# A change to a kernel

A Trainium2 kernel in raw Bass. Each change is traced through the code before it is run; then its result is given, and at the end why.

## The inputs

From the reference program:

~~~python
D_MODEL = 1024
BATCH = 1
SEQ = 256
DEPTH = 2
N_HEADS_MLA = 8
MLA_QK_NOPE = 64
MLA_QK_ROPE = 32
MLA_V = 64
MLA_Q_RANK = 768
MLA_KV_RANK = 256
MLA_QK = MLA_QK_NOPE + MLA_QK_ROPE
N_HEADS_SB = 8
SB_HEAD = 64
N_HEADS_MOBA = 8
MOBA_HEAD = 64
MOBA_BLOCK = 256
MOBA_TOPK = 3
MOBA_Q_CHUNK = 32
Q_BLOCK = 128
ROPE_THETA = 500000.0
PARTIAL_ROPE_DIM = MOBA_HEAD // 4
D_FF = 4 * D_MODEL
N_BRANCH = 3
EPS = 1e-6
NEG_INF = -1e30
W_MLA = N_HEADS_MLA * MLA_V
W_SB = N_HEADS_SB * SB_HEAD
W_MOBA = N_HEADS_MOBA * MOBA_HEAD
IN_SPLITS = (MLA_Q_RANK, MLA_KV_RANK, MLA_QK_ROPE, 3 * W_SB, 3 * W_MOBA, N_BRANCH * D_MODEL)
D_IN = sum(IN_SPLITS)
SPLIT_POINTS = [int(v) for v in np.cumsum(IN_SPLITS)[:-1]]
N_A_LAYERS = DEPTH // 2
N_B_LAYERS = DEPTH - N_A_LAYERS
N_DENSE = (DEPTH + 1) // 2
N_MOE = DEPTH // 2
ROPE_THETA_2 = 10000.0
LN_EPS = 1e-5
DN_ALPHA = (2.0 * DEPTH) ** 0.25
DN_BETA = (8.0 * DEPTH) ** -0.25
RET_HEADS = 4
RET_DK = D_MODEL // RET_HEADS
NSA_HEADS = 16
def setup_inputs(seed=0):
    out = dict(first_inputs(seed))
    for name, value in second_inputs(seed + 1).items():
        if name != "x":
            out[name + "_2"] = value
    return out
def setup_inputs(seed=0):
    import zlib
    import numpy as np
    out = dict(_drawn_inputs(seed))
    spreads = {}
    factors = {'norm1_g': 3.93,
     'q_norm_g': 8.0,
     'kv_norm_g': 8.0,
     'ret_gn_g_2': 17.796,
     'cmp_k_pe_2': 8.0,
     'cmp_k_w1_2': 2.858,
     'cmp_v_pe_2': 3.748}
    for name, (base, spread) in spreads.items():
        noise = np.random.default_rng([zlib.crc32(name.encode()), seed]).standard_normal(out[name].shape)
        drawn = base * np.exp(spread * noise) if base else spread * noise
        out[name] = __import__('jax').numpy.asarray(drawn.astype(out[name].dtype))
    for name, factor in factors.items():
        out[name] = (out[name] * factor).astype(out[name].dtype)
    return out
~~~

## The kernel

This version passes the check below. Parts that the changes do not touch are left out, as marked.

~~~python
from contextlib import ExitStack
import numpy as np
import concourse.bass as bass
from concourse import mybir
F32 = mybir.dt.float32
F32R = mybir.dt.float32r
BF16 = mybir.dt.bfloat16
I32 = mybir.dt.int32
ALU = mybir.AluOpType
ACT = mybir.ActivationFunctionType
AX = mybir.AxisListType.X
P = 128
S = 256
NT = S // P
D = 1024
DEPTH = 2
RING = 4
LEAD = 3
EXPERT_RING = 12
UROWS = 2
UCOLS = 512
USIZE = UROWS * UCOLS
KB = D // P
HD = 64
NH = 8
# ... lines 26 to 34 left out
RET_H, RET_DK, RET_DV = 4, 256, 512
NSA_H, NSA_G = 16, 4
CMP_LEN, CMP_STRIDE, N_CMP, CMP_HID = 32, 16, 15, 256
D_FF2, N_EXP, D_FFE = 2816, 8, 3584
RELU2, SWIGLU, EXPERT = (512, 4, 1, 2), (256, 4, 2, 2), (512, 8, 1, 1)
# ... lines 40 to 47 stand in the diff
        chunks += [(l, "a", i * 512, 3 * D + i * 512) for i in range(4)]
        after += [base + 4 + 3 * i for i in range(24)]
        own += [True] * 24
        rest = [(l, "b", 2 * D + i * 512, 5 * D + i * 512) for i in range(2)]
        if l + 1 < DEPTH:
            rest += [(l + 1, "b", i * 512, i * 512) for i in range(4)]
        chunks += rest
        after += [base + ATT_UNITS + 8 * n + 6 + 2 * i for n in range(len(rest)) for i in range(4)]
        own += [False] * (4 * len(rest))
# ... lines 57 to 63 stand in the diff
FIRST_EXPERT_RAW = FIRST_EXPERT_UNIT + len(RAW_MODS)
def mods_through(unit):
    return sum(MOD_AFTER[m] <= unit for m in RAW_MODS)
def mods_after(unit):
# ... lines 68 to 81 stand in the diff
    tok = np.arange(S, dtype=f)
    def table(freqs, fn):
        ang = tok[:, None] * freqs[None, :]
        return fn(ang).astype(f).reshape(NT, P, -1).transpose(1, 0, 2).reshape(P, -1)
# ... lines 86 to 90 left out
    parts = {
        "ident": p == q, "minus_from": np.where(p >= q, -1.0, 0.0), "minus": -np.ones((P, P)), "ones": np.ones((P, P)), "earlier": p < q,
        "causal": np.concatenate([np.zeros((P, P)), np.where(q <= p, 0.0, NEG)], 1),
        "iota": np.broadcast_to(q, (P, P)),
# ... lines 95 to 104 left out
    const = np.concatenate([np.asarray(parts[n], f) for n, _ in CONST_WIDTHS], axis=1)
# ... lines 106 to 113 left out
    def at(self, name, more=0):
        v = self.n.get(name, 0) + more
        for reg, stride in self.loops:
            if stride.get(name):
                v = reg * stride[name] + v
        return v
    def add(self, name, k=1):
        self.n[name] = self.n.get(name, 0) + k
# ... lines 122 to 151 left out
class Silent:
    def _nothing(self, *a, **k):
        return self
    wait_ge = sem_inc = then_inc = drain = matmul = transpose = activation = dma_start = _nothing
# ... lines 156 to 159 left out
    before, loops = dict(c.n), c.loops
# ... lines 161 to 173 left out
def program(nc, a, consts, decays, out):
    ctx = ExitStack()
    with ctx:
        def sb(name, shape, dt=F32):
            return ctx.enter_context(nc.sbuf_tensor(name, shape, dt))
        def sem(name):
            return ctx.enter_context(nc.semaphore(name))
        raw = sb("raw", [P, RING, USIZE])
        whi = sb("whi", [P, RING, USIZE], F32R)
        wlo = sb("wlo", [P, RING, USIZE], F32R)
        const = sb("const", [P, NCONST])
        x = sb("x", [P, NT, D])
        work = sb("work", [P, NT, D])
# ... lines 187 to 190 left out
        c_col = sb("c_col", [P, KB])
        mod_a = sb("mod_a", [P, 3 * D])
        mod_b = sb("mod_b", [P, 3 * D])
        gain_a = sb("gain_a", [P, D])
        gain_b = sb("gain_b", [P, D])
        att = sb("att", [P, 6144])
        rope_tab = sb("rope_tab", [P, NT, 2 * (16 + 8)])
        st = sb("st", [P, 160])
        nmax = sb("nmax", [P, 32])
        rsum = sb("rsum", [P, 32])
        ident16 = sb("ident16", [P, P], BF16)
        masks16 = sb("masks16", [P, 3 * P], BF16)
        causal16, strict16 = masks16[:, P:3 * P], masks16[:, 0:2 * P]
# ... lines 204 to 206 left out
        ps = ctx.enter_context(nc.psum_tensor("ps", [P, 8, 512], F32))
        with ExitStack() as attentions:
            proj = attentions.enter_context(nc.sbuf_tensor("proj", [P, NT, 2560], F32))
            qT = attentions.enter_context(nc.sbuf_tensor("qT", [P, NH, S], F32))
            kT = attentions.enter_context(nc.sbuf_tensor("kT", [P, NH, S], F32))
            mod_sum = attentions.enter_context(nc.sbuf_tensor("mod_sum", [P, 2, 512], F32))
# ... lines 213 to 220 left out
        def k_(name):
            return const[:, CONST_AT[name][0]:CONST_AT[name][1]]
        ident = k_("ident")
# ... lines 224 to 236 left out
        job_dve = sem("job_dve")
        src_ready = sem("src_ready")
        vec_ready = sem("vec_ready")
        act_ready = sem("act_ready")
# ... lines 241 to 246 left out
        comb_free = sem("comb_free")
        gain_a_ready, gain_b_ready = sem("gain_a_ready"), sem("gain_b_ready")
        gain_a_used, gain_b_used = sem("gain_a_used"), sem("gain_b_used")
        bias_ready = [sem(f"bias_ready{i}") for i in range(4)]
        bias_used = [sem(f"bias_used{i}") for i in range(4)]
        mod_used, mod_summed = sem("mod_used"), sem("mod_summed")
        ada_ready = sem("ada_ready")
        key_ready = sem("key_ready")
# ... lines 255 to 266 stand in the diff
        side_p = [att[:, i * 1024:(i + 1) * 1024] for i in range(2)]
        side_pT = [att[:, 3072 + g * 1024:4096 + g * 1024] for g in range(3)]
        side_out = att[:, 0:1024].rearrange("p (t n) -> p t n", t=NT)
        stick_p = [att[:, g * 1024:(g + 1) * 1024] for g in range(3)]
        stick_lb = att[:, 3072:4096]
        stick_keep = [att[:, 4096:5120], att[:, 5120:6144], att[:, 5120:6144]]
        stick_out = att[:, 3072:4096].rearrange("p (t n) -> p t n", t=NT)
        scores_at = ps[:, 4:6, :].rearrange("p b n -> p (b n)")
        q_up = mod_a[:, 0:1536].rearrange("p (t n) -> p t n", t=NT)
        k_cat = work[:, :, 0:768]
        act_tmp = att[:, 0:1024].rearrange("p (t n) -> p t n", t=NT)
        hidden = att[:, 1024:2048].rearrange("p (t n) -> p t n", t=NT)
# ... lines 279 to 288 left out
        CW = NSA_G * N_CMP
# ... lines 290 to 305 left out
        CH = NH * N_CMP
# ... lines 307 to 310 left out
        NSA_GROUPS = [(s, kind, t, h0, n) for s in range(2) for kind in range(2) for t, h0, n in HEAD_GROUPS]
# ... lines 312 to 326 left out
        def pe_program(pe, c):
            def clear(e):
                e.wait_ge(t_lo, c.at("t", 2))
                e.wait_ge(job_act, c.at("job_a", 1))
                e.wait_ge(job_dve, c.at("job_d", 1))
# ... lines 332 to 337 left out
            def unit(e, lhs, tiles, k0, banks, width, first, last, blocks=UROWS, at=0):
                slot, _ = c.slot()
# ... lines 340 to 347 left out
                for t in range(tiles):
                    for j in range(blocks):
                        w = slice(j * USIZE // blocks, j * USIZE // blocks + width)
                        mm = e.matmul(ps[0:lhs[2], banks[t], at:at + width], lhs[0][:, k0 + j, t * P:t * P + lhs[2]],
                                      wlo[:, slot, w], start=False, stop=last and j == blocks - 1)
                mm.then_inc(unit_used, 1)
# ... lines 354 to 356 left out
            def half_unit(e, lhs, t, ahead, k0, bank, width, first, last, blocks=UROWS, at=0):
                slot, _ = c.slot(ahead)
# ... lines 359 to 365 left out
                for j in range(blocks):
                    w = slice(j * USIZE // blocks, j * USIZE // blocks + width)
                    mm = e.matmul(ps[:, bank, at:at + width], lhs[0][:, k0 + j, t * P:(t + 1) * P], wlo[:, slot, w],
                                  start=False, stop=last and j == blocks - 1)
                return mm
            def by_tile(e, lhs, group, between={}, tell=False):
                for t in range(NT):
                    for i, (k0, banks, width, first, last, blocks, at) in enumerate(group):
                        for piece in between.get((t, i), ()):
                            piece(e)
                        mm = half_unit(e, lhs, t, i if t == 0 else 0, k0, banks[t], width, first, last, blocks, at)
                        if t == 0:
                            if last and tell:
                                mm.then_inc(tile_used, 1)
                            continue
                        mm.then_inc(unit_used, 1)
# ... lines 382 to 453 left out
            def side_turn(e, src, blocks):
                e.wait_ge(job_act, c.at("job_a", 1))
                e.wait_ge(job_dve, c.at("job_d", 1))
                turn(e, src, blocks)
            def sum_modulation(e):
                n = c.n.get("mod", 0)
                e.wait_ge(t_lo, c.at("t", 2))
                e.wait_ge(job_dve, c.at("job_d", 1))
                e.wait_ge(mod_used, 4 * n + 4)
                e.matmul(ps[:, 7, :], k_("ones"), mod_sum[:, n % 2, :], start=True, stop=True).then_inc(mod_summed, 1)
                c.add("mod")
                c.add("job_d")
# ... lines 466 to 476 left out
            def side_scores(g, paired):
                t, h0, n = HEAD_GROUPS[g]
                per, w = 512 // (P * (t + 1)), P * (t + 1)
                def piece(e):
# ... lines 481 to 495 left out
                    mm.then_inc(score_ready, 1)
# ... lines 497 to 509 left out
            def side_outputs(v, paired):
                def piece(e):
                    e.wait_ge(job_act, c.at("job_a", 1))
                    e.wait_ge(job_dve, c.at("job_d", 1))
# ... lines 514 to 520 left out
                    mm.then_inc(pv_ready, 1)
# ... lines 522 to 527 left out
            def stick_scores(g):
                def piece(e):
# ... lines 530 to 532 left out
                    else:
                        e.wait_ge(job_act, c.at("job_a", 1))
                        e.wait_ge(job_dve, c.at("job_d", 1))
# ... lines 536 to 548 left out
                    mm.then_inc(score_ready, 1)
                return piece
            def stick_sums(g):
                def piece(e):
# ... lines 553 to 561 left out
                    mm.then_inc(score_ready, 1)
# ... lines 563 to 744 left out
                def at(w, *pieces):
                    c.weave.setdefault(base + SIDE + w, []).extend(pieces)
# ... lines 747 to 837 left out
            def retention(e):
# ... lines 839 to 859 left out
                for h in range(RET_H):
                    for b in range(2):
                        mm = e.matmul(ps[:, 0, h * P:(h + 1) * P], kT[:, 2 * h + b, P:S],
                                      qT[:, 2 * h + b, P:S], start=b == 0, stop=b == 1)
                mm.then_inc(score_ready, 1)
# ... lines 865 to 893 left out
            def sparse_attention(e):
# ... lines 895 to 930 left out
                def keys(e, bank):
                    for b in range(2):
                        mm = e.matmul(ps[:, bank, 0:CW], cmp_w2_twice[:, b * P:(b + 1) * P], cmp_hidT[:, b, :],
                                      start=b == 0, stop=b == 1)
                    return mm
                def values(e, bank):
                    for s in range(2):
                        for b in range(2):
                            mm = e.matmul(ps[0:CH, bank, s * HD:(s + 1) * HD], cmp_hid_heads[:, b, s * CH:(s + 1) * CH],
# ... lines 940 to 950 left out
            def experts(e):
# ... lines 952 to 955 left out
                def fill(e, bank):
                    n = 0
                    for b in range(KB):
                        for part, r in ((xh, router_h), (xh, router_l), (xl, router_h)):
                            mm = e.matmul(ps[0:N_EXP, bank, 0:S], r[:, b, :], part[:, b, :],
# ... lines 961 to 979 left out
                def gather(b):
                    def columns(half, part):
                        def fill(e, bank):
                            for j in range(4):
                                k = half * 4 + j
                                for t in range(NT):
                                    mm = e.matmul(ps[:, bank, j * P:(j + 1) * P], part[:, t, k * P:(k + 1) * P],
# ... lines 987 to 993 left out
                def scatter(b):
                    def part(t, n):
                        def piece(e):
# ... lines 997 to 999 left out
                            e.wait_ge(comb_free, c.at("comb", 1))
# ... lines 1001 to 1007 left out
                def one_expert(e, b, last=False):
# ... lines 1009 to 1015 left out
                    else:
# ... lines 1017 to 1020 left out
                        e.sem_inc(pe_tick, 1)
# ... lines 1022 to 1028 left out
                def one_round(e, r):
# ... lines 1030 to 1043 left out
                    one_expert(e, 0)
                    one_expert(e, 1, last=True)
                    for piece in scatter(1):
                        piece(e)
                loop(e, c, n_rounds, one_round)
# ... lines 1049 to 1056 stand in the diff
            swiglu_dense(pe)
            sparse_attention(pe)
            experts(pe)
        def act_program(act, c):
            def split(e, ahead):
                slot, _ = c.slot(ahead)
                at, turn_ = c.raw_slot(ahead)
                src, ready = raw[:, at, :], raw_ready[at]
                if c.expert_slot(ahead):
                    at, turn_ = c.expert_slot(ahead)
                    src, ready = expert_raw[at], expert_ready[at]
                e.wait_ge(ready, turn_ * 16 + 16)
                e.wait_ge(unit_used, c.at("unit", ahead + 1))
                e.activation(whi[:, slot, :], src, ACT.Copy).then_inc(split_hi, 1)
            def pass_units(e, n, pieces={}, first=0):
# ... lines 1072 to 1078 left out
            def chunk(e, rows, read=None, pieces={}):
# ... lines 1080 to 1082 left out
                if read is None:
                    e.wait_ge(evac_dve, c.at("chunk", 2))
                    e.sem_inc(evac_act, 1)
# ... lines 1086 to 1134 left out
            def root(e, n):
                vec(e)
                e.activation(st[:, 8:8 + n], st[:, 0:n], ACT.Sqrt).then_inc(act_ready, 1)
            def root_of_squares(e, sources):
                for i, v in enumerate(sources):
                    if i:
                        e.drain()
                    if i == 0 or len(sources) == NT:
                        vec(e)
                    e.activation(att[:, 5120:5120 + v.shape[-1]], v, ACT.Square, accum_out=st[:, i:i + 1])
                e.drain()
                for i in range(0, len(sources), NT):
                    r = e.activation(st[:, 8 + i:8 + i + NT], st[:, i:i + NT], ACT.Sqrt, bias=k_("eps"),
                                     scale=1.0 / sources[i].shape[-1])
                r.then_inc(act_ready, 1)
            def ready_root(e):
                e.activation(st[:, 30:31], k_("eps"), ACT.Sqrt)
            def half_square(e, t, n):
                e.drain()
                e.activation(att[:, 5120:5632], x[:, t, n * 512:(n + 1) * 512], ACT.Square,
                             accum_out=st[:, 2 * n + t:2 * n + t + 1])
# ... lines 1156 to 1158 left out
            def tile_root(e, t):
# ... lines 1160 to 1162 left out
                e.activation(st[:, 8 + t:9 + t], st[:, 2 + t:3 + t], ACT.Sqrt, bias=st[:, 26 + t:27 + t],
                             scale=1.0 / D).then_inc(act_ready, 1)
            def nothing_to_read(e, chunks=1):
                c.add("chunk", chunks)
                e.drain().then_inc(evac_act, chunks)
# ... lines 1168 to 1181 left out
            def layer_norm_roots(e, units):
                pass_units(e, 1)
                ready_root(e)
                for t in range(NT):
                    vec(e)
                    e.activation(st[:, 8 + t:9 + t], st[:, t:t + 1], ACT.Sqrt).then_inc(act_ready, 1)
# ... lines 1188 to 1195 left out
            def side_exponentials(g, scale, paired):
                t, h0, n = HEAD_GROUPS[g]
                w = P * (t + 1)
                def piece(e):
                    c.add("score")
                    vec(e)
                    for place_, j in enumerate(bank_order(n) if paired else range(n)):
                        at, span = t * NH + h0, slice(place_ * w, (place_ + 1) * w)
                        ex = e.activation(side_p[g % 2][:, span], scores_at[:, span], ACT.Exp, scale=scale,
                                          bias=nmax[:, at + place_:at + place_ + 1], accum_out=rsum[:, at + j:at + j + 1])
# ... lines 1206 to 1210 left out
            def stick_soft(g):
                def piece(e):
# ... lines 1213 to 1216 left out
                    e.drain().then_inc(act_ready, 1)
                    e.activation(soft, soft, ACT.Exp, scale=-1.0)
                    e.drain()
                    e.activation(soft, soft, ACT.Ln, bias=1.0).then_inc(act_ready, 1)
# ... lines 1221 to 1232 left out
            def own_attention(e):
# ... lines 1234 to 1236 left out
                e.activation(cmp_p, cmp_p, ACT.Exp).then_inc(act_ready, 1)
                def exponentials(i):
# ... lines 1239 to 1242 left out
                    for place_, h in enumerate(bank_order(n)):
                        span = slice(place_ * w, (place_ + 1) * w)
                        ex = e.activation(own_p[i % 2][:, span], sc[:, span], ACT.Exp, scale=0.125,
                                          bias=nmax[:, at + place_:at + place_ + 1], accum_out=rsum[:, at + h:at + h + 1])
# ... lines 1247 to 1286 left out
            def layer(e, l):
                base = c.n.get("unit", 0)
                def at(w, *pieces):
                    c.weave.setdefault(base + SIDE + w, []).extend(pieces)
                def lat_squares(first, width, at_):
                    def piece(e):
                        if at_ == 0:
                            vec(e)
                        for t in range(NT):
                            e.drain()
                            e.activation(att[:, 5120:5120 + width], proj[:, t, first:first + width], ACT.Square,
                                         accum_out=st[:, at_ + t:at_ + t + 1])
                        e.drain()
                        r = e.activation(st[:, 8 + at_:10 + at_], st[:, at_:at_ + 2], ACT.Sqrt, bias=k_("eps"), scale=1.0 / width)
                        if at_:
                            r.then_inc(act_ready, 1)
# ... lines 1303 to 1388 left out
            def sparse_attention(e):
# ... lines 1390 to 1399 left out
                for w in range(2):
                    vec(e)
                    e.activation(flat_h[w], flat[w], ACT.Copy).then_inc(act_ready, 1)
# ... lines 1403 to 1420 left out
            def experts(e):
                turn_second(e)
                vec(e)
                e.activation(router_h, router, ACT.Copy).then_inc(act_ready, 1)
                vec(e)
                e.activation(xth, x[:, :, :], ACT.Copy).then_inc(act_ready, 1)
# ... lines 1427 to 1429 left out
                e.activation(rt[:, 0:16], rt[:, 0:16], ACT.Exp).then_inc(act_ready, 1)
# ... lines 1431 to 1446 left out
                def one_round(e, r):
# ... lines 1448 to 1456 left out
                    one_expert(e, 1, last=True)
                    output(e)
                loop(e, c, n_rounds, one_round)
            act.wait_ge(c_ready, 16)
# ... lines 1461 to 1470 stand in the diff
            mlp(act, yh, D_FF2, SWIGLU, lambda e: layer_norm_roots(e, 2))
            sparse_attention(act)
            experts(act)
            act.wait_ge(vec_ready_last, 1)
            act.activation(st[:, 8:10], st[:, 0:2], ACT.Sqrt).then_inc(last_root, 1)
# ... lines 1476 to 1479 left out
        def gather_jobs(plain, b):
            out_ = []
            for half in range(2):
                for part in range(2):
                    out_.append(plain(gathered[b][part][:, half * 4:half * 4 + 4, :],
# ... lines 1485 to 1498 left out
        def dve_program(dve, c):
            def split(e, ahead):
                slot, _ = c.slot(ahead)
                src = expert_raw[c.expert_slot(ahead)[0]] if c.expert_slot(ahead) else raw[:, c.raw_slot(ahead)[0], :]
                e.wait_ge(split_hi, c.at("unit", ahead + 1))
                e.tensor_tensor(wlo[:, slot, :], src, whi[:, slot, :].bitcast(F32),
                                ALU.subtract).then_inc(split_lo, 1)
                if not c.loops and e is not SILENT:
                    for m in mods_after(c.n.get("unit", 0) + ahead):
                        add_modulation(e, m)
            def add_modulation(e, m):
                n, total = m // 4, mod_sum[:, m // 4 % 2, :]
                if MOD_OWN[m]:
                    w = ada_raw[:, :].rearrange("p (j n) -> p j n", j=UROWS)
                    e.wait_ge(ada_ready, OWN_MODS.index(m) * 16 + 16)
                else:
                    r = RAW_OF_MOD[m]
                    w = raw[:, r % RING, :].rearrange("p (j n) -> p j n", j=UROWS)
                    e.wait_ge(raw_ready[r % RING], r // RING * 16 + 16)
                for j in range(UROWS):
                    k = m % 4 * UROWS + j
                    if k == 0:
                        if n > 1:
                            e.wait_ge(mod_summed, n - 1)
                        last = e.tensor_scalar(total, w[:, j, :], c_col[:, k:k + 1], None, ALU.mult)
                    else:
                        e.drain()
                        last = e.scalar_tensor_tensor(total, w[:, j, :], c_col[:, k:k + 1], total, ALU.mult, ALU.add)
                last.then_inc(mod_used, 1)
            def take_modulation(e):
                n = c.n.get("mod", 0)
                l, name, to, _ = MOD_CHUNKS[n]
                buf = {"a": mod_a, "b": mod_b}[name]
                e.wait_ge(bias_ready[2 * (name == "b") + (to >= 2 * D)], 16 * (l + 1))
                e.wait_ge(mod_summed, n + 1)
                e.tensor_tensor(buf[:, to:to + 512], ps[:, 7, :], buf[:, to:to + 512], ALU.add).then_inc(job_dve, 1)
                c.add("mod")
# ... lines 1536 to 1543 left out
            def chunk(e, rows, read=None, pieces=()):
# ... lines 1545 to 1547 left out
                if read is None:
                    e.wait_ge(evac_act, c.at("chunk", 2))
                    e.sem_inc(evac_dve, 1)
# ... lines 1551 to 1584 left out
            def jobs(e, copies):
                for copy in copies:
# ... lines 1587 to 1590 left out
                    if side == 1:
                        e.wait_ge(job_ready, c.at("job"))
                        copy(e, 7).then_inc(job_dve, 1)
            def plain(dst, src):
                return lambda e, bank: e.tensor_copy(dst, src(bank))
            def to_act(e):
                e.drain().then_inc(vec_ready, 1)
            def from_act(e):
                c.add("act")
                e.wait_ge(act_ready, c.at("act"))
            def to_pe(e):
                e.drain().then_inc(src_ready, 1)
# ... lines 1603 to 1605 left out
            def inverse_root(e, n):
                from_act(e)
                e.reciprocal(st[:, 16:16 + n], st[:, 8:8 + n])
                e.drain()
            def take_gain(e, which, loads=1):
                name, ready = (("ga", gain_a_ready), ("gb", gain_b_ready))[which]
                c.add(name, loads)
                e.wait_ge(ready, c.at(name) * 16)
            def scale_gain(e, mod):
                take_gain(e, 0)
                e.drain()
                e.scalar_tensor_tensor(mod[:, D:2 * D], mod[:, D:2 * D], 1.0, gain_a[:, :], ALU.add, ALU.mult)
                e.drain().then_inc(gain_a_used, 1)
            def scaled_half(e, mod, t, n):
                w = slice(n * 512, (n + 1) * 512)
                e.tensor_tensor(work[:, t, w], x[:, t, w], mod[:, D + n * 512:D + (n + 1) * 512], ALU.mult)
# ... lines 1622 to 1625 left out
            def shifted_tile(e, mod, t):
                e.scalar_tensor_tensor(work[:, t, :], work[:, t, :], st[:, 16 + t:17 + t], mod[:, 0:D], ALU.mult, ALU.add)
                to_pe(e)
# ... lines 1629 to 1746 left out
            def layer(e, l):
                base = c.n.get("unit", 0)
                def at(w, *pieces):
                    c.weave.setdefault(base + SIDE + w, []).extend(pieces)
                def lat_written(e):
                    chunks_read_by_act(e)
                    e.sem_inc(vec_ready, 1)
                def lat_norm(e):
# ... lines 1755 to 1761 left out
                    e.drain().then_inc(gain_b_used, 1)
# ... lines 1763 to 1770 left out
                def rope_tiles(src, heads, half, cos, sin):
# ... lines 1772 to 1775 left out
                    rope(e, src[:, :, :, 0:half], src[:, :, :, half:2 * half],
                         cos.rearrange("p t (o d) -> p t o d", o=1).broadcast_to(shape),
                         sin.rearrange("p t (o d) -> p t o d", o=1).broadcast_to(shape), t1, t2)
                def query_rope(e):
                    rope_tiles(q_up.rearrange("p t (h d) -> p t h d", h=NH)[:, :, :, HD:MLA_QK], NH, 16, cos_mla, sin_mla)
                    to_pe(e)
                def key_rope(e):
                    rope_tiles(mb_qkv[:, :, 0:1024].rearrange("p t (h d) -> p t h d", h=2 * NH), 2 * NH, 8, cos_mb, sin_mb)
                    e.sem_inc(bias_used[0], 1)
                    to_pe(e)
                def merged(e):
                    to_pe(e)
                def gates_used(e):
                    to_pe(e)
                    e.sem_inc(bias_used[2], 1)
                def values_used(e):
                    e.sem_inc(bias_used[3], 1)
# ... lines 1793 to 1798 stand in the diff
                at(-5, shared_key(0))
                at(-4, turned(0))
                at(-3, turned(4))
                at(-1, wide_copies(kT, P, 0))
                at(0, shared_key(1))
                at(1, stick_copy(0))
                at(2, stick_logs(0), take_modulation)
# ... lines 1806 to 1811 left out
                at(12, stick_logs(2), wide_copies(kT, MLA_QK, 0))
# ... lines 1813 to 1892 left out
                def projected(t, n):
# ... lines 1894 to 1898 left out
                    if t:
                        e.sem_inc(evac_dve, 1)
                    if t and n:
                        e.sem_inc(bias_used[1], 1)
# ... lines 1903 to 1909 left out
                def from_mlp(e):
                    def columns(t, n):
# ... lines 1912 to 1915 left out
                        if t and n:
                            e.sem_inc(evac_dve, 1)
# ... lines 1918 to 1930 left out
                    if l + 1 == DEPTH:
                        e.sem_inc(gain_a_used, 1)
# ... lines 1933 to 1952 left out
            def last_layer_norm(e):
# ... lines 1954 to 1966 left out
                e.sem_inc(gain_a_used, 1)
                e.sem_inc(gain_b_used, 1)
            def add_columns(e, t, n, src):
# ... lines 1970 to 1972 left out
                if t and n:
                    e.sem_inc(evac_dve, 1)
# ... lines 1975 to 1987 left out
            def layer_norm_by_tile(e, units, src, done=()):
# ... lines 1989 to 2011 left out
                e.sem_inc(gain_a_used, 1)
                e.sem_inc(gain_b_used, 1)
# ... lines 2014 to 2090 left out
            def sparse_attention(e):
# ... lines 2092 to 2138 left out
                for w in range(2):
# ... lines 2140 to 2144 left out
                    e.sem_inc(evac_dve, 1)
                def values(e, bank):
                    own = const[0:CH, CONST_AT["own_head"][0]:CONST_AT["own_head"][1]]
# ... lines 2148 to 2202 left out
            def own_attention(e):
# ... lines 2204 to 2216 left out
                def output(i):
                    s, kind, t, _, _ = NSA_GROUPS[i]
# ... lines 2219 to 2245 left out
            def experts(e):
# ... lines 2247 to 2259 left out
                for t in range(NT):
                    other = logit[:, t, :].rearrange("p (o f) -> p o f", o=1).broadcast_to([P, N_EXP, N_EXP])
                    own = logit[:, t, :].rearrange("p (e o) -> p e o", o=1).broadcast_to([P, N_EXP, N_EXP])
# ... lines 2263 to 2266 left out
                    e.tensor_tensor(cmp_b[:, t], cmp_b[:, t], k_("lower_index").rearrange("p (e f) -> p e f", e=N_EXP), ALU.mult)
# ... lines 2268 to 2301 left out
                e.sem_inc(rounds_ready, 1)
# ... lines 2303 to 2310 left out
                        e.tensor_scalar(onehot[b][:, t, :], k_("iota"), now[b][:, t:t + 1], now[b][:, 2 + t:3 + t],
                                        ALU.is_equal, ALU.mult)
# ... lines 2313 to 2318 left out
                def add_output(b):
                    def part(t, n):
                        def piece(e):
# ... lines 2322 to 2324 left out
                            e.scalar_tensor_tensor(x[:, t, w], ps[:, 4 + n, :], now[b][:, 4 + t:5 + t], x[:, t, w],
                                                   ALU.mult, ALU.add).then_inc(comb_free, 1)
# ... lines 2327 to 2342 left out
                def one_round(e, r):
# ... lines 2344 to 2355 left out
                    one_expert(e, N_EXP - 1, 1, last=True)
                    output(e)
                    for piece in add_output(1):
                        piece(e)
                    e.drain()
                    e.tensor_scalar(place[:, :, 0:N_EXP], place[:, :, 0:N_EXP], -float(CAP), None, ALU.add)
# ... lines 2362 to 2375 stand in the diff
            inv = const[:, CONST_AT["inv_mla"][0]:CONST_AT["inv_mb"][1]]
            for t in range(NT):
                dve.tensor_scalar(angle[:, 0, t, :], inv, posf[:, t:t + 1], None, ALU.mult)
            dve.drain()
# ... lines 2380 to 2383 left out
            flat_turns = [turns[:, w].rearrange("p t n -> p (t n)") for w in range(2)]
# ... lines 2385 to 2397 left out
            dve.tensor_scalar(st[:, 32:128], st[:, 32:128], float(np.float32(3.1415925)), float(np.float32(-3.1415925)),
                              ALU.min, ALU.max)
            to_act(dve)
            from_act(dve)
            for w, (a_mla, a_mb) in enumerate(((16, 40), (0, 32))):
# ... lines 2403 to 2428 stand in the diff
            mlp(dve, (yh, yl), D_FF2, SWIGLU, lambda e: layer_norm_by_tile(e, 2, mlp_sum))
            sparse_attention(dve)
            experts(dve)
            half_moments(dve, 0)
            last_layer_norm(dve)
            dve.sem_inc(x_done, 1)
        extra_used, rounds_ready = sem("extra_used"), sem("rounds_ready")
        last_gain, x_done = sem("last_gain"), sem("x_done")
        def sp_program(sp, c):
            def load(e, src):
                slot, _ = c.raw_slot()
# ... lines 2440 to 2454 left out
            def buffer_free(e, r):
                before = r - RING
                if before in MOD_OF_RAW:
                    e.wait_ge(mod_used, MOD_OF_RAW[before] + 1)
                elif before >= 0:
                    e.wait_ge(split_lo, before - sum(o < before for o in MOD_OF_RAW) + 1 + RING)
            def ada_rows(m):
                l, _, _, first = MOD_CHUNKS[m // 4]
                return rows(a["w_ada"][l], m % 4 * UROWS * P)[:, :, first:first + 512]
            def load_own_modulation(e, m):
                i = OWN_MODS.index(m)
                if i:
                    e.wait_ge(mod_used, OWN_MODS[i - 1] + 1)
                e.dma_start(ada_raw[:, :].rearrange("p (j n) -> p j n", j=UROWS), ada_rows(m)).then_inc(ada_ready, 16)
            def load_modulation(e, m):
                r = RAW_OF_MOD[m]
                buffer_free(e, r)
                e.dma_start(raw[:, r % RING, :].rearrange("p (j n) -> p j n", j=UROWS),
                            ada_rows(m)).then_inc(raw_ready[r % RING], 16)
            def load_expert(e, src, first=False):
                at, _ = c.expert_slot()
                e.wait_ge(split_lo, c.at("unit", 1 if first else 1 + RING - EXPERT_RING))
# ... lines 2477 to 2537 left out
            def experts(e):
# ... lines 2539 to 2550 left out
                def one_round(e, r):
                    mlp_in(e, w_in[0], D_FFE, EXPERT, 0, range(LEAD, 8))
                    loop(e, c, N_EXP - 1, one_expert)
                    def body(e, s):
                        mlp_in(e, w_in[N_EXP - 1], D_FFE, EXPERT, s + 1)
                        mlp_out(e, w_out[N_EXP - 1], EXPERT, s)
                    loop(e, c, D_FFE // 512 - 1, body)
# ... lines 2558 to 2571 stand in the diff
                loop(sp, c, 2, lambda e, i: [columns(e, a["ret_w_in_2"][0], D, i * D + (part * 2048 + side * 512))
                                             for side in range(2)])
            for kg, n in [(kg, n) for kg in range(6) for n in range(2)] + [(kg, n) for n in range(2) for kg in (6, 7)]:
                load(sp, rows(a["ret_w_out_2"][0], kg * 256)[:, :, n * 512:(n + 1) * 512])
            mlp(sp, a["ffn_w_in_2"][0], a["ffn_w_out_2"][0], D_FF2, SWIGLU)
            for i in range(2):
                columns(sp, a["nsa_w_q_2"][0], D, i * 512)
            columns(sp, a["nsa_w_q_2"][0], D, 1024, 48)
            for i in range(3):
                columns(sp, a["nsa_w_kv_2"], D, i * 512)
            columns(sp, a["cmp_k_w1_2"], 2048, 0, CMP_HID)
            columns(sp, a["cmp_v_w1_2"], 2048, 0, CMP_HID)
            for n in range(2):
                columns(sp, a["nsa_w_out_2"][0], D, n * 512)
            experts(sp)
            sp.wait_ge(x_done, 1)
            sp.dma_start(out.rearrange("o (t p) n -> p (o t) n", p=P), x[:, :, :]).then_inc(stored, 16)
            sp.wait_ge(stored, 16)
        def pool_program(pool, c):
            def broadcast(v, n):
                return v.rearrange("(o n) -> o n", o=1).broadcast_to([P, n])
            def after(e, used, name):
                c.add(name)
                e.wait_ge(used, c.at(name))
# ... lines 2596 to 2602 stand in the diff
                               (mod_b[:, 0:2 * D], 0, 2 * D), (mod_b[:, 2 * D:3 * D], 5 * D, 6 * D))[region]
                after(e, bias_used[region], f"bias{region}")
                e.dma_start(buf, broadcast(a["b_ada"][l][at:to], to - at)).then_inc(bias_ready[region], 16)
            def layer(e, l):
                load_bias(e, l, 1)
                after(e, gain_b_used, "gb")
                e.dma_start(gain_b[:, 0:768], broadcast(a["q_norm_g"][l], 768)).then_inc(gain_b_ready, 16)
                e.dma_start(gain_b[:, 768:1024], broadcast(a["kv_norm_g"][l], 256)).then_inc(gain_b_ready, 16)
                after(e, gain_a_used, "ga")
                e.dma_start(gain_a[:, :], broadcast(a["norm2_g"][l], D)).then_inc(gain_a_ready, 16)
                load_bias(e, l, 3)
                load_bias(e, l, 0)
                if l + 1 < DEPTH:
# ... lines 2616 to 2624 stand in the diff
            pool.dma_start(gain_a[:, :], broadcast(a["final_norm_g"], D)).then_inc(gain_a_ready, 16)
            for i in range(4):
                after(pool, gain_a_used, "ga")
                if i == 0:
                    pool.dma_start(mod_a[:, 0:1024], decays).then_inc(extra_ready, 16)
                    pool.dma_start(mod_a[:, 1024:3072], broadcast(a["ret_gn_g_2"][0], 2048)).then_inc(extra_ready, 16)
                ready = gain_a_ready if i < 3 else last_gain
                pool.dma_start(gain_a[:, :], broadcast(a["ln_g_2"][i // 2][i % 2], D)).then_inc(ready, 16)
                after(pool, gain_b_used, "gb")
# ... lines 2634 to 2646 left out
        def _(pool):
            pool_program(pool, Counts())
        @block.sync
        def _(sp):
            sp_program(sp, Counts())
        @block.tensor
        def _(pe):
            pe_program(pe, Counts())
        @block.scalar
        def _(act):
            act_program(act, Counts())
        @block.vector
        def _(dve):
# ... lines 2660 to 2665 left out
def kernel(**inputs):
# ... lines 2667 to 2669 left out
    const, decay = shape_constants()
# ... lines 2671 to 2678 left out
~~~

## The check

Each version is built for the chip and then run in the instruction-level simulator with its race detector on. The run must end, and the outputs must be finite and agree with the reference within bounds. A version can fail by a data race, a semaphore race, a deadlock, NaN or inf, wrong values, a read of memory that it has not written, or a refusal by the build. The simulator fills memory that was never written with NaN and refuses most reads of bytes that still belong to an earlier tile. The race detector takes semaphore waits and drains, with what follows from them, as order. Queue order serves between TensorE's matmuls and transposes, except in the row-tile case below; on another engine it does not order a compute instruction's write after an earlier compute instruction's read, whatever the distance. It also counts as data races, when nothing orders them, two engines on one PSUM bank and 32-partition quadrant, reads included; two matmuls from different row tiles of one tiling mode into one bank and quadrant; and two Pool instructions in which different Q7 cores both read or both write the same 16 partitions, the cores being counted from each operand's start partition. A wait on an engine's compute instruction covers its earlier compute instructions. Most reads of SBUF or PSUM bytes last written under another tensor's name are refused, padding included.

## Change 1, to the kernel above

~~~diff
--- before.py
+++ after.py
@@ -40,8 +40,10 @@
 CAP = 128
 ATT_UNITS, FF_UNITS = 88, 64
 SIDE = 24
+FIRST_MODS = 16
+FIRST_LOADS = [m for n in (2, 0) for u in range(4) for m in (4 * n + u, 4 * n + 4 + u)]
 def modulation_schedule():
-    chunks, after, own = [(0, "b", i * 512, i * 512) for i in range(4)], [-1] * 16, [False] * 16
+    chunks, after, own = [(0, "b", i * 512, i * 512) for i in range(4)], [-2] * FIRST_MODS, [True] * FIRST_MODS
     for l in range(DEPTH):
         base = l * (ATT_UNITS + FF_UNITS)
         chunks += [(l, "a", 2 * D + i * 512, 2 * D + i * 512) for i in range(2)]
@@ -57,7 +59,7 @@
     return chunks, after, own
 MOD_CHUNKS, MOD_AFTER, MOD_OWN = modulation_schedule()
 RAW_MODS = [m for m, own in enumerate(MOD_OWN) if not own]
-OWN_MODS = [m for m, own in enumerate(MOD_OWN) if own]
+OWN_MODS = [m for m, own in enumerate(MOD_OWN) if own and m >= FIRST_MODS]
 RAW_OF_MOD = {m: MOD_AFTER[m] + 1 + i for i, m in enumerate(RAW_MODS)}
 MOD_OF_RAW = {r: m for m, r in RAW_OF_MOD.items()}
 FIRST_EXPERT_UNIT = 482
@@ -68,14 +70,16 @@
     return [m for m, after in enumerate(MOD_AFTER) if after == unit]
 HEAD_GROUPS = [(0, 0, NH), (1, 0, NH // 2), (1, NH // 2, NH // 2)]
 TWO_PI = 2.0 * np.pi
-CONST_WIDTHS = [("ident", P), ("minus_from", P), ("minus", P), ("ones", P), ("earlier", P), ("causal", 2 * P), ("iota", P),
+CONST_WIDTHS = [("ident", P), ("ones", P), ("inv_mla", 16), ("inv_mb", 8), ("eps", 1),
+                ("minus_from", P), ("minus", P), ("earlier", P), ("causal", 2 * P), ("iota", P),
                 ("cmp_mask", 2 * N_CMP), ("cmp_valid", 2 * N_CMP), ("ret_cos", 2 * P), ("ret_sin", 2 * P),
-                ("nsa_cos", 64), ("nsa_sin", 64), ("inv_mla", 16), ("inv_mb", 8), ("lower_index", 64), ("eps", 1), ("not_earlier", P), ("own_head", NH)]
+                ("nsa_cos", 64), ("nsa_sin", 64), ("lower_index", 64), ("not_earlier", P), ("own_head", NH)]
 CONST_AT, _n = {}, 0
 for _name, _w in CONST_WIDTHS:
     CONST_AT[_name] = (_n, _n + _w)
     _n += _w
 NCONST = _n
+NFIRST = CONST_AT["minus_from"][0]
 def shape_constants():
     f = np.float32
     p, q = np.arange(P)[:, None], np.arange(P)[None, :]
@@ -255,12 +259,19 @@
         out_hi, out_lo = sem("out_hi"), sem("out_lo")
         pool_tick, pe_tick, dve_tick = sem("pool_tick"), sem("pe_tick"), sem("dve_tick")
         const_ready, x_ready, c_ready = sem("const_ready"), sem("x_ready"), sem("c_ready")
+        tables_ready = sem("tables_ready")
+        raw_cleared, first_used = sem("raw_cleared"), sem("first_used")
+        first_ready = [sem(f"first_ready{m}") for m in range(FIRST_MODS)]
         positions_ready = sem("positions_ready")
         zero_ready = sem("zero_ready")
         extra_ready = sem("extra_ready")
         stored = sem("stored")
         expert_raw = ([raw[:, (FIRST_EXPERT_RAW + i) % RING, :] for i in range(RING)] + [mod_b[:, i * USIZE:(i + 1) * USIZE] for i in range(3)]
                       + [work[:, i, :] for i in range(NT)] + [spare[:, i, :] for i in range(3)])
+        first_raw = [b.rearrange("p j n -> p (j n)")[:, i * USIZE:(i + 1) * USIZE] for b, n in ((proj[:, :, :], 5), (qT[:, :, :], 2), (kT[:, :, :], 2))
+                     for i in range(n)]
+        first_raw += [b[:, i * USIZE:(i + 1) * USIZE] for b, first, n in ((att, 1, 5), (mod_a, 0, 2)) for i in range(first, first + n)]
+        c_rows = att[:, 0:1024].rearrange("p (k s) -> p k s", k=KB)
         sb_qkv = mod_b[:, :].rearrange("p (t n) -> p t n", t=NT)
         mb_qkv = proj[:, :, 1024:2560]
         gates = mod_b[:, 0:2 * D].rearrange("p (t n) -> p t n", t=NT)
@@ -1049,8 +1060,26 @@
             pe.wait_ge(const_ready, 16)
             pe.wait_ge(zero_ready, 1)
             pe.wait_ge(c_ready, 17)
-            for _ in range(4):
-                sum_modulation(pe)
+            def first_product(e, m, bank):
+                e.wait_ge(first_ready[m], 16)
+                for j in range(UROWS):
+                    k = m % 4 * UROWS + j
+                    mm = e.matmul(ps[:, bank, :], c_rows[:, k, :], first_raw[m][:, j * 512:(j + 1) * 512], start=k == 0, stop=k == KB - 1)
+                return mm
+            def first_sum(e, half):
+                e.wait_ge(first_used, 4 * half + 4)
+                e.matmul(ps[:, 2 * half + 1, :], k_("ones"), mod_sum[:, half, :], start=True, stop=True).then_inc(mod_summed, 1)
+            for u in range(4):
+                mm = first_product(pe, 8 + u, 0)
+            mm.then_inc(mod_summed, 1)
+            for u in range(4):
+                mm = first_product(pe, u, 2)
+                if u == 0:
+                    first_sum(pe, 0)
+            mm.then_inc(mod_summed, 1)
+            first_sum(pe, 1)
+            pe.sem_inc(pe_tick, 1)
+            c.add("mod", 4)
             for l in range(DEPTH):
                 layer(pe, l)
             retention(pe)
@@ -1461,10 +1490,15 @@
             act.activation(c_col[:, :], st[:, 16:24], ACT.Silu).then_inc(act_ready, 1)
             vec(act)
             act.activation(st[:, 32:128], st[:, 32:128], ACT.Sin).then_inc(act_ready, 1)
-            for u in range(LEAD):
+            act.wait_ge(x_ready, 16)
+            for t in range(NT):
+                act.activation(work[:, t, :], x[:, t, :], ACT.Square, accum_out=st[:, t:t + 1])
+            act.drain()
+            act.activation(st[:, 8:10], st[:, 0:2], ACT.Sqrt, bias=k_("eps"), scale=1.0 / D).then_inc(act_ready, 1)
+            for u in range(LEAD - 1):
                 split(act, u)
-            root_of_squares(act, [x[:, t, :] for t in range(NT)])
             turn(act, xh, KB, by_tile=(0,))
+            split(act, LEAD - 1)
             for l in range(DEPTH):
                 layer(act, l)
             retention(act)
@@ -1793,6 +1827,13 @@
                 def turned(first, blocks=4):
                     return lambda e: turn(e, yh[:, first:first + blocks, :], yl[:, first:first + blocks, :], blocks)
                 mla = float(1.0 / np.sqrt(MLA_QK))
+                def bf16_tables(e):
+                    e.wait_ge(tables_ready, 16)
+                    e.tensor_copy(ident16[:, :], ident)
+                    e.tensor_copy(causal16, k_("causal"))
+                    e.tensor_copy(masks16[:, 0:P], k_("not_earlier"))
+                if l == 0:
+                    at(-16, bf16_tables)
                 at(-11, lat_written, take_modulation)
                 at(-9, lat_norm)
                 at(-6, scaled_copies(qT, 0.125))
@@ -2362,14 +2403,12 @@
                     e.drain()
                 loop(e, c, n_rounds, one_round)
             dve.wait_ge(const_ready, 16)
-            dve.tensor_copy(ident16[:, :], ident)
-            dve.tensor_copy(causal16, k_("causal"))
-            dve.tensor_copy(masks16[:, 0:P], k_("not_earlier"))
             from_act(dve)
+            dve.tensor_copy(c_rows, c_col[:, :].rearrange("p (k o) -> p k o", o=1).broadcast_to([P, KB, P]))
             dve.drain().then_inc(c_ready, 1)
             dve.wait_ge(positions_ready, 16)
             angle = st[:, 32:128].rearrange("p (w t n) -> p w t n", w=2, t=NT)
-            turns = att[:, 0:96].rearrange("p (w t n) -> p w t n", w=2, t=NT)
+            turns = work[:, 0, 0:96].rearrange("p (w t n) -> p w t n", w=2, t=NT)
             posf = st[:, 24:26]
             dve.tensor_copy(posf, posi[:, :])
             dve.drain()
@@ -2403,26 +2442,57 @@
                 dve.tensor_copy(rope_tab[:, :, a_mla:a_mla + 16], angle[:, w, :, 0:16])
                 dve.tensor_copy(rope_tab[:, :, a_mb:a_mb + 8], angle[:, w, :, 16:24])
             dve.drain()
-            for m in range(16):
-                add_modulation(dve, m)
-                if m % 4 == 3 and m > 4:
-                    take_modulation(dve)
-            take_modulation(dve)
-            for u in range(LEAD):
-                split(dve, u)
-            dve.drain()
-            scale_gain(dve, mod_b)
-            dve.wait_ge(x_ready, 16)
-            dve.sem_inc(dve_tick, 1)
-            for _ in range(NT):
-                to_act(dve)
+            def first_sums(e, m, half):
+                total = mod_sum[:, half, :]
+                e.wait_ge(first_ready[m], 16)
+                for j in range(UROWS):
+                    k, w = m % 4 * UROWS + j, first_raw[m][:, j * 512:(j + 1) * 512]
+                    if k == 0:
+                        last = e.tensor_scalar(total, w, c_col[:, k:k + 1], None, ALU.mult)
+                    else:
+                        e.drain()
+                        last = e.scalar_tensor_tensor(total, w, c_col[:, k:k + 1], total, ALU.mult, ALU.add)
+                last.then_inc(first_used, 1)
+            def first_scale(e, n):
+                w = slice(D + n * 512, D + (n + 1) * 512)
+                e.wait_ge(mod_summed, n + 1)
+                e.tensor_tensor(mod_b[:, w], ps[:, n, :], mod_b[:, w], ALU.add)
+                e.drain()
+                e.scalar_tensor_tensor(mod_b[:, w], mod_b[:, w], 1.0, gain_a[:, n * 512:(n + 1) * 512], ALU.add, ALU.mult)
+                e.drain()
+                for t in range(NT):
+                    v = work[:, t, n * 512:(n + 1) * 512]
+                    e.scalar_tensor_tensor(v, x[:, t, n * 512:(n + 1) * 512], st[:, 16 + t:17 + t], mod_b[:, w], ALU.mult, ALU.mult)
+                e.drain()
+                for t in range(NT):
+                    v = work[:, t, n * 512:(n + 1) * 512]
+                    e.tensor_tensor(v, v, mod_b[:, n * 512:(n + 1) * 512], ALU.add)
+            def first_shift(e, t, n):
+                v = work[:, t, n * 512:(n + 1) * 512]
+                if t == 0:
+                    e.wait_ge(mod_summed, 3 + n)
+                e.tensor_tensor(v, v, ps[:, 2 + n, :], ALU.add)
+            for u in range(4):
+                first_sums(dve, 12 + u, 0)
+            first_sums(dve, 4, 1)
+            inverse_root(dve, NT)
+            take_gain(dve, 0)
+            dve.wait_ge(bias_ready[2], 16)
+            first_scale(dve, 0)
+            first_sums(dve, 5, 1)
+            first_scale(dve, 1)
+            dve.drain().then_inc(gain_a_used, 1)
+            first_sums(dve, 6, 1)
+            first_sums(dve, 7, 1)
             for t in range(NT):
                 for n in range(2):
-                    scaled_half(dve, mod_b, t, n)
-            inverse_root(dve, NT)
-            for t in range(NT):
-                shifted_tile(dve, mod_b, t)
+                    first_shift(dve, t, n)
+                to_pe(dve)
+            c.add("mod", 4)
+            split(dve, 0)
             turn_first(dve)
+            for u in range(1, LEAD):
+                split(dve, u)
             for l in range(DEPTH):
                 layer(dve, l)
             retention(dve)
@@ -2558,14 +2628,16 @@
                     mlp_out(e, w_out[N_EXP - 1], EXPERT, D_FFE // 512 - 1)
                     mlp_in(e, w_in[0], D_FFE, EXPERT, 0, range(LEAD))
                 loop(e, c, n_rounds, one_round)
-            sp.dma_start(const[:, :], consts).then_inc(const_ready, 16)
+            sp.dma_start(const[:, 0:NFIRST], consts[:, 0:NFIRST]).then_inc(const_ready, 16)
             sp.dma_start(st[:, 16:24], a["c"].rearrange("o (k p) -> p (o k)", p=P),
                          allow_slow_non_contiguous=True).then_inc(c_ready, 16)
             sp.dma_start(posi[:, :], a["positions"].rearrange("o (t p) -> p (o t)", p=P),
                          allow_slow_non_contiguous=True).then_inc(positions_ready, 16)
-            for m in range(16):
-                load_modulation(sp, m)
-            sp.dma_start(x[:, :, :], a["x"].rearrange("o (t p) n -> p (o t) n", p=P)).then_inc(x_ready, 16)
+            for i, m in enumerate(FIRST_LOADS):
+                sp.dma_start(first_raw[m].rearrange("p (j n) -> p j n", j=UROWS), ada_rows(m)).then_inc(first_ready[m], 16)
+                if i == 7:
+                    sp.dma_start(x[:, :, :], a["x"].rearrange("o (t p) n -> p (o t) n", p=P)).then_inc(x_ready, 16)
+            sp.wait_ge(raw_cleared, 1)
             for l in range(DEPTH):
                 layer(sp, l)
             for part in range(3):
@@ -2596,7 +2668,8 @@
                 e.sem_inc(pool_tick, 1)
             pool.memset(zero[:, :], 0.0).then_inc(zero_ready, 1)
             for s, n in ((split_lo, RING), (unit_used, RING), (evac_act, 2), (evac_dve, 2), (t_lo, 2), (job_act, 1),
-                         (job_dve, 1), (comb_free, 2), (gain_a_used, 1), (gain_b_used, 1), (bias_used[1], 1), (bias_used[2], 1)):
+                         (job_dve, 1), (comb_free, 2), (gain_a_used, 1), (gain_b_used, 1), (bias_used[1], 1), (bias_used[2], 1),
+                         (mod_used, FIRST_MODS)):
                 pool.sem_inc(s, n)
             def load_bias(e, l, region):
                 buf, at, to = ((mod_a[:, 0:2 * D], 3 * D, 5 * D), (mod_a[:, 2 * D:3 * D], 2 * D, 3 * D),
@@ -2616,9 +2689,15 @@
                     after(e, gain_a_used, "ga")
                     e.dma_start(gain_a[:, :], broadcast(a["norm1_g"][l + 1], D)).then_inc(gain_a_ready, 16)
                     load_bias(e, l + 1, 2)
+            narrow = raw[:, :, :].rearrange("p r (j n) -> p (r j) n", j=UROWS)[:, :, 352:512]
+            pool.memset(narrow, 0.0).then_inc(raw_cleared, 1)
+            pool.wait_ge(first_used, 1)
             load_bias(pool, 0, 2)
+            pool.wait_ge(first_used, 2)
             after(pool, gain_a_used, "ga")
             pool.dma_start(gain_a[:, :], broadcast(a["norm1_g"][0], D)).then_inc(gain_a_ready, 16)
+            pool.wait_ge(first_used, FIRST_MODS // 2)
+            pool.dma_start(const[:, NFIRST:], consts[:, NFIRST:]).then_inc(tables_ready, 16)
             for l in range(DEPTH):
                 layer(pool, l)
             after(pool, gain_a_used, "ga")
~~~

### Trace

1. Hunks in order.
- Constants: the first 16 modulation loads become "own" with `after` -2. `OWN_MODS` drops them and `FIRST_LOADS` orders them.
- `CONST_WIDTHS` is reordered. `NFIRST` = 128+128+16+8+1 = 281.
- New semaphores; `first_raw` (16 buffers in proj, qT, kT, att, mod_a); `c_rows` in att[0:1024].
- PE: four `sum_modulation` calls become products in banks 0 and 2 and sums in banks 1 and 3.
- ACT: squares of x into `work`, one Sqrt, splits 0 and 1, the turn, split 2.
- DVE: bf16 tables move into the weave at -16; `turns` moves to `work`; a new prologue replaces 16 `add_modulation` calls, the scale and the shift.
- SP: split const load, 16 first loads, x after the eighth, a wait on `raw_cleared`.
- Pool: a seed of 16 on `mod_used`, a memset of `narrow`, three waits on `first_used`, the table load.

2. Buffers. proj gives 5 (2·2560 = 5·1024), qT 2, kT 2, att slices 1..5 5, mod_a 2: 16 in all. Indices 0-4 are proj, 5-6 qT, 7-8 kT, 9-13 att[1024:6144], 14-15 mod_a[0:2048]. `c_rows` ends at att 1024, so there is no overlap. `load_bias` region 1 is mod_a[2048:3072], clear of buffers 14 and 15. Each DMA writes under the tensor name through which the buffer is read. Closed.

3. Raw numbering. `RAW_MODS` now excludes m 0..15, so every later `RAW_OF_MOD` falls by 16 and unit 0 uses raw index 0 instead of 16. 16 is a multiple of RING=4, so slots are unchanged and turns fall by 4, matching the four loads per slot that disappeared. `buffer_free` with r<4 has before<0 and waits for nothing, right for empty buffers. `FIRST_EXPERT_RAW` shifts by the same 16. `mods_after` never meets -2 for unit+ahead >= 0.

4. Does a split now read raw bytes never written? Formerly the 512-wide modulation loads filled all of raw. `split` copies all 1024 columns, and 768+256+32 = 1056 = 3·352 suggests first units 352 wide. `narrow` zeroes 352:512 of both halves in all four slots. `raw_cleared` is awaited by SP before any layer load, and the DMA's `raw_ready` carries the order to ACT, then `split_hi` to DVE. The load's own lines are left out. The printed 352 closes it.

5. `mod_used`. It formerly reached 16 from DVE; Pool now seeds 16. `sum_modulation` with n=4 waits for 20 = 16+4 after m=16..19. Can DVE increments arrive unordered with the seed? DVE's first `add_modulation` comes after `take_gain`, which waits on a DMA Pool issues after seeding. Ordered.
`mod_summed` rises by 1 for chunk 2, 1 for half 0, 1 for chunk 0, 1 for half 1: 4, as before. `add_modulation` n=4 reuses mod_sum[0] after >=3 (read at 2); n=5 reuses mod_sum[1] after >=4. `take_modulation` n=4 waits for 5. The removed `job_d` additions match the four removed `job_dve` increments, so the seed of 1 still pairs.

6. PE products. m=8..11: k runs 0..7, start at k=0, stop at k=7, bank 0. `c_rows[:, k, :]` repeats c[p,k] over 128 columns, so every output row is the sum over p of c·w. m=0..3 does the same in bank 2; after u=0 the half-0 sum goes to bank 1, which does not disturb bank 2's open group. The Trainium skill (PSUM) says `first_mm` clears only the output's bank over its quadrants. fp32 operands, 512 columns, one bank: legal. `c_rows` is covered by `c_ready` 17, "ones" by `const_ready`. DVE's increment to 17 follows Silu, which waited for 16, so no wait is ambiguous.

7. DVE sums. m=12..15 accumulate in mod_sum[0], m=4..7 in mod_sum[1]; every k>0 drains first. `first_used` reaches 4, then 5 after m=4, 6 after m=5, 8 after m=7. PE waits for 4 and 8.
Deadlock? Pool needs 1, then 2, before bias and gain; DVE has reached 5 before `take_gain`. The table load needs 8, after which DVE does not wait for Pool until `bf16_tables`. `first_scale(1)` needs mod_summed 2, which, past PE's opening waits, needs first_used 4 and loads only. The last shift needs mod_summed 4, hence first_used 8, already issued. No cycle.

8. ACT. vec count: the two `vec` calls of `root_of_squares` and the NT `to_act` calls go together; the Sin pair stays. act_ready: Silu 1, Sin 2, Sqrt 3; DVE's three `from_act` match. Does Square overwrite `turns` in work[:,0,0:96]? DVE's `to_act` drains before Sin, and the squares follow `vec`; the printed later lines read only `angle`. Lines inside the range reduction are left out. The two squares have separate outputs and accumulators, with a drain before Sqrt. "eps" lies below 281 and is ordered through DVE's const wait. ACT waits `x_ready`; DVE reads x after act_ready 3, so the removed DVE wait is covered.

9. `first_scale(0)`: mod_b[1024:1536] += bank 0, drain, (+1)·gain, drain, work = x·inverse·scale, drain, + bias shift mod_b[0:512]. n=1 is the same on 512 columns later. `first_shift` adds banks 2 and 3, completing the shift. Before the shift, the `gain_a_used` drain covers the last writes of work. `first_scale` writes work only after Sqrt's act_ready, later than the Squares. Chunk 3 is scale half 1 in bank 1, chunk 1 shift half 1 in bank 3: indices agree. Each DVE operation has one PSUM input. `gain_a_used` is raised once, as in `scale_gain`.

10. Bank conflict: `to_pe` for tile 0 comes before tile 1's reads of banks 2 and 3. What does PE write then? The turn's bank lines are left out. `sum_modulation` uses bank 7 and waits `t_lo` at lag 2, and the jobs use 7, which points to 6/7 for turns. The first unit's matmuls need `t_lo` from tile 0's turn, which DVE raises in `turn_first`, only after all shifts. No overlap shows.

11. Splits around the turn: ACT does 0, 1, turn, 2; DVE does 0, turn_first, 1, 2. If PE needed unit 1 before finishing that turn it would hang. ACT's `by_tile=(0,)` and the name `turn_first`, beside `turn_second`, point to tile 0 alone, which needs no unit. Bodies are left out.

12. Overwrites. att, qT, kT, proj and mod_a are next written inside the layer, after PE semaphores that follow src_ready, and so after the PE products and DVE's drained reads.

13. Tables. `at(-16, bf16_tables)` keys unit 24-16 = 8, before lat_written at 13. The weave consumer is left out; a unit of the first group that skipped the weave would leave ident16 unwritten. The wait on `tables_ready` and later DVE signals cover other readers of const from 281 up. `inv_mla` and `inv_mb` stay adjacent in the first part.

14. Weighing: counts, banks and orders agree in the printed lines. Riskiest is the overlay of `first_raw` on layer buffers, closed by the drain in `to_pe` and PE's own order; next the weave at unit 8 and the turn order, which rest on omitted lines. The forecast is a pass.

Verdict before the run: it passes the check (chance of passing: 77 in 100).

### Result

The version passed the check. It also gave the right result on a Trainium2 chip.

## Why change 1 passed

A near version read memory that it had not written, or went out of bounds:

~~~text
RuntimeError: Attempt to read data for sbuf tensor raw (id: 6) accessed memory that's partially uninitialized
~~~

From that version to this one (the hunks that bear on the fault; 4 others are left out):

~~~diff
--- before.py
+++ after.py
@@ -261,4 +261,5 @@
         const_ready, x_ready, c_ready = sem("const_ready"), sem("x_ready"), sem("c_ready")
         tables_ready = sem("tables_ready")
+        raw_cleared, first_used = sem("raw_cleared"), sem("first_used")
         first_ready = [sem(f"first_ready{m}") for m in range(FIRST_MODS)]
         positions_ready = sem("positions_ready")
@@ -2638,4 +2638,5 @@
                 if i == 7:
                     sp.dma_start(x[:, :, :], a["x"].rearrange("o (t p) n -> p (o t) n", p=P)).then_inc(x_ready, 16)
+            sp.wait_ge(raw_cleared, 1)
             for l in range(DEPTH):
                 layer(sp, l)
@@ -2688,10 +2690,12 @@
                     e.dma_start(gain_a[:, :], broadcast(a["norm1_g"][l + 1], D)).then_inc(gain_a_ready, 16)
                     load_bias(e, l + 1, 2)
-            pool.wait_ge(mod_used, 1)
+            narrow = raw[:, :, :].rearrange("p r (j n) -> p (r j) n", j=UROWS)[:, :, 352:512]
+            pool.memset(narrow, 0.0).then_inc(raw_cleared, 1)
+            pool.wait_ge(first_used, 1)
             load_bias(pool, 0, 2)
-            pool.wait_ge(mod_used, 2)
+            pool.wait_ge(first_used, 2)
             after(pool, gain_a_used, "ga")
             pool.dma_start(gain_a[:, :], broadcast(a["norm1_g"][0], D)).then_inc(gain_a_ready, 16)
-            pool.wait_ge(mod_used, FIRST_MODS)
+            pool.wait_ge(first_used, FIRST_MODS // 2)
             pool.dma_start(const[:, NFIRST:], consts[:, NFIRST:]).then_inc(tables_ready, 16)
             for l in range(DEPTH):
~~~

The easiest break is the first read of `raw`. Before the change sixteen modulation loads of 2 x 512 columns went through four slots, so all of `raw` was written before any weight unit arrived. The change sends them to `first_raw`, yet `split` still reads a whole slot: `e.activation(whi[:, slot, :], src, ACT.Copy)`. A unit narrower than 512 columns leaves the tail of each half unwritten.

`pool.memset(narrow, 0.0).then_inc(raw_cleared, 1)` writes columns 352 to 511 of both halves of all four slots. `sp.wait_ge(raw_cleared, 1)` stands before every layer load, so the memset cannot land on loaded weights.

The near version lacks the memset and that wait, and its run stopped on `raw` as "partially uninitialized". The message names the tensor, not the reader; likely it is ACT's `split` of a narrow early unit, DVE's `split` reading the same slot only after `split_hi`. The load lines giving the width are left out; 352 fits 768+256+32 = 1056 = 3 x 352. The deciding rule, that unwritten memory may as a rule not be read, comes from the check and the message. In the earlier passing kernel the modulation loads supplied those bytes.

The trace in hindsight. Step 4 decided it: it asked whether `split` reads bytes of `raw` that nothing wrote, and closed that with `narrow` and `raw_cleared`, the lines the near version lacks. The recounts hold: 281 constant columns, sixteen buffers, `mod_summed` at 4, a wait for 20 = 16+4, and three `act_ready` increments for three `from_act`. Step 4's unit width, step 10's turn banks, step 11's turn bodies, step 13's weave consumer and step 8's range-reduction lines rested on left-out code. The pass settles for the simulator that no hang, race or unwritten `ident16` arose there; the chip result was right as well.

To carry over. When a change moves early loads out of a staging buffer, check whether later full-width reads relied on those loads to have written columns that narrower loads leave untouched, and whether a replacement write is ordered before the narrow loads.
